# A change to a kernel

A Trainium2 kernel in raw Bass. Each change is traced through the code before it is run; then its result is given, and at the end why.

## The inputs

From the reference program:

~~~python
D_MODEL = 1024
BATCH = 1
SEQ = 256
DEPTH = 2
GRID_W = 64
CTX_LEN = 256
HEAD_DIM = 64
N_SLOTS = D_MODEL // HEAD_DIM
CONV_CH = D_MODEL // 2
CONV_W = 3
NA_HEADS = N_SLOTS // 2
NA_ROWS = 8
NA_COLS = 16
SWA_HEADS = N_SLOTS // 2
SWA_KV_HEADS = max(1, SWA_HEADS // 4)
SWA_WINDOW = 128
BLOCK = 128
DIFF_HEADS = N_SLOTS // 4
D_FF = 256 * math.ceil(8 * D_MODEL / 3 / 256)
N_EXPERTS = 8
TOP_K = 2
D_FF_EXPERT = D_FF // 2
ROPE_THETA = 10000.0
EPS = 1e-6
NEG = -1e30
N_EVEN = (DEPTH + 1) // 2
N_ODD = DEPTH // 2
NA_W = NA_HEADS * HEAD_DIM
EV_Q = 3 * CONV_CH + NA_W
EV_KV = 2 * NA_W
EV_OUT = CONV_CH + NA_W
C_Q = SWA_HEADS * HEAD_DIM
C_KV = SWA_KV_HEADS * HEAD_DIM
D_QK = DIFF_HEADS * 2 * HEAD_DIM
D_V = DIFF_HEADS * 2 * HEAD_DIM
OD_Q = C_Q + D_QK
OD_KV = 2 * C_KV + D_QK + D_V
OD_OUT = C_Q + D_V
DEPTH_2 = 1
A_HEAD_DIM = 64
A_HEADS_PER_GROUP = 4
A_GROUPS = ((128, 1), (512, 4), (2048, 16))
A_HEADS = A_HEADS_PER_GROUP * len(A_GROUPS)
B_HEADS = 8
B_NOPE = 64
def setup_inputs(seed=0):
    out = dict(first_inputs(seed))
    for name, value in second_inputs(seed + 1).items():
        if name != "x":
            out[name + "_2"] = value
    return out
def setup_inputs(seed=0):
    import zlib
    import numpy as np
    out = dict(_drawn_inputs(seed))
    spreads = {}
    factors = {'ev_q_g': 8.0,
     'ev_k_g': 8.0,
     'ev_rpb': 8.0,
     'od_cq_g': 8.0,
     'od_ck_g': 8.0,
     'od_sink': 8.0,
     'od_dq_g': 8.0,
     'od_dk_g': 5.448,
     'od_lam_q1': 3.032,
     'od_lam_k2': 5.406,
     'b_gate_2': 8.0,
     'mla_q_norm_2': 3.251,
     'od_subln_g': 3.112}
    for name, (base, spread) in spreads.items():
        noise = np.random.default_rng([zlib.crc32(name.encode()), seed]).standard_normal(out[name].shape)
        drawn = base * np.exp(spread * noise) if base else spread * noise
        out[name] = jnp.asarray(drawn.astype(out[name].dtype))
    for name, factor in factors.items():
        out[name] = (out[name] * factor).astype(out[name].dtype)
    return out
~~~

## The kernel

This version passes the check below. Parts that the changes do not touch are left out, as marked.

~~~python
import itertools
import math
from collections import Counter
from contextlib import ExitStack
import numpy as np
import concourse.bass as bass
from concourse import mybir
F32 = mybir.dt.float32
R32 = mybir.dt.float32r
U32 = mybir.dt.uint32
I32 = mybir.dt.int32
ALU = mybir.AluOpType
# ... lines 13 to 54 left out
def constants():
# ... lines 56 to 73 left out
    col = np.arange(64)
# ... lines 75 to 82 left out
    for dil in (1, 4, 16):
        masks.append((dist % dil == 0) & (dist // dil <= 64))
# ... lines 85 to 106 left out
JOINT = {
# ... lines 108 to 115 left out
    "ff_v": ("fth", "fhl", "rt", "tsq", "thl"), "ff_a": ("fsil", "fhh", "trl", "thh"),
# ... lines 117 to 126 left out
class Book:
    def __init__(self):
        self.at, self.now, self.sems, self.counting, self.by = {}, Counter(), {}, True, {}
    def did(self, name, *key, by=1):
        sem = SEM_OF.get(name, name)
        self.now[sem] += by
        if self.counting:
            assert (name, *key) not in self.at, (name, key)
            assert self.by.setdefault(sem, self.engine) == self.engine, (name, sem)
            self.at[name, *key] = sem, self.now[sem]
        assert self.at[name, *key] == (sem, self.now[sem]), (name, key)
# ... lines 138 to 155 left out
class Weight:
    def __init__(self, name, shape, at=None, turned=False):
        self.name, self.at, self.turned = name, [(0, n) for n in shape] if at is None else at, turned
    def __getitem__(self, idx):
        idx = idx if isinstance(idx, tuple) else (idx,)
        spans, out = list(self.at), []
        for span in spans:
            if isinstance(span, int):
                out.append(span)
# ... lines 165 to 167 left out
            if isinstance(want, int):
                out.append(a + want)
            else:
                lo, hi, _ = want.indices(b - a)
                out.append((a + lo, a + hi))
# ... lines 173 to 183 left out
        at = [p for p in self.at if not (isinstance(p, tuple) and isinstance(p[0], tuple))]
# ... lines 185 to 188 left out
class Packed:
    def __init__(self):
        self.start, self.size, self.blocks = {}, Counter(), {}
    def place(self, w):
        key = w.key()
        if key not in self.start:
# ... lines 195 to 200 left out
            self.blocks.setdefault(w.name, []).append(w)
# ... lines 202 to 215 left out
def _build(nc, ctx, I, cst_d, scr_d, out_d, packed):
# ... lines 217 to 219 left out
    FIRST, LAST = 16512, 229344
    def cols(name, col, n, dt=F32, parts=128):
        assert FIRST + 4 * (col + n) <= LAST, (name, col + n)
        return nc.alloc_sbuf_tensor_at(name, [parts, n], dt, offset=FIRST + 4 * col)[:, :]
    class Region:
# ... lines 225 to 228 left out
            x = cols(f"{self.name}{self.n}_", self.col, n, dt, parts)
            self.col += -(-n // 8) * 8
            return x
        def pair(self, n):
            return self(n, R32), self(n, R32)
        def some(self, count, n):
            return [self(n) for _ in range(count)]
    E0 = Region("keep", 0)
    cst = E0(NCORE)
    ident = cst[:, IDN:IDN + 128]
    H = E0(4 * D)
    h_t = [H[:, t * D:(t + 1) * D] for t in range(4)]
    VT, MODT = E0(256), E0(128)
    GMs, G16 = E0.some(2, 16), E0(128, F32, 16)
    STQ = E0(32, R32).rearrange("p (k v) -> p k v", v=4)
    GBC, SM = E0(2048), E0(384)
    EXPO = E0(8)
    SLOT0 = E0.col
    WORK = SLOT0 + 3 * 4096
    slot_raw, slot_lo, slot_hi, slot_sum = [], [], [], []
    def slot(col):
        s = len(slot_raw)
        slot_raw.append(cols(f"raw{s}_", col, 2048))
        slot_lo.append(cols(f"wlo{s}_", col, 2048, R32))
        slot_hi.append(cols(f"whi{s}_", col + 2048, 2048, R32))
        slot_sum.append(cols(f"wsum{s}_", col + 2048, 2048))
        return s
    for s in range(3):
        slot(SLOT0 + s * 4096)
    CB0 = (LAST - FIRST) // 4 - 2048
    CB = cols("silu_rows", CB0, 2048)
    PS = [ctx.enter_context(nc.psum_tensor(f"ps{i}", [128, 512], F32))[:, :] for i in range(8)]
    LA = Region("in", WORK)
    QT3, KT3 = v3(LA.pair(2048), 4), v3(LA.pair(2048), 4)
    V = LA(2048)
    V3 = V.rearrange("p (t f) -> p t f", t=4)
    XSa = LA.some(2, 1024)
    CV0 = LA.some(4, 512)
    BREV = LA.some(2, 2048)
    LB0 = LA.col
    AT4a = v3(LA.pair(4096), KT)
    TMa = LA.some(2, 512)
    GC, CUB = LA(1024), LA(516)
    GROW = [GC[:, 0:512], GC[:, 512:1024]]
    TMa.append(GROW[0])
    RP = CUB[:, 0:128]
    PTa = LA.some(2, 512)
    assert LA.col <= CB0
    XQ = [XSa[i // 2][:, (i % 2) * 512:(i % 2 + 1) * 512] for i in range(4)]
    slot_e = [slot(WORK + n) for n in (0, 4096, 14336, 18432, 22528)]
    YNT, Pa = QT3, XQ
    YNa = [BREV[0][:, t * 512:(t + 1) * 512] for t in range(2)]
    LB = Region("att", LB0)
    YC, TMPa = v3(LB.pair(2048), 4), LB.some(4, 512)
    LF = Region("ffn", WORK)
    AT4f = v3(LF.pair(4096), KT)
    LF0 = LF.col
    XSf, TMf = LF.some(4, 1024), LF.some(3, 512)
    LF.col = LF0
    HIDf = v3(LF.pair(11 * 512), 11)
    SILf, THDf = LF.some(3, 512), LF.some(3, 512)
# ... lines 290 to 296 stand in the diff
    TC, TS, LM, LP = A3(512), A3(512), A3(8), A3(128)
    CQ3, DQ3, DK3, CK3 = (v3(A3.pair(n), k) for n, k in ((1024, 4), (1024, 4), (2048, 4), (1024, 2)))
    CV = A3(512).rearrange("p (t f) -> p t f", t=4)
    DV = A3(2048).rearrange("p (t f) -> p t f", t=4)
    AT4o = v3(A3.pair(4096), KT)
    A30 = A3.col
    TMo = A3.some(3, 512)
    assert A3.col <= slot_f_end
    A3.col = A30
    XN, XR, XT, SQ = A3.some(2, 512), A3.some(4, 512), A3.some(2, 512), A3.some(2, 512)
    Po = A3.some(4, 512) + [h_t[t][:, o:o + 512] for t in (2, 3) for o in (0, 512)]
    PTo, YNo = A3.some(2, 512), A3.some(2, 512)
    M = Region("moe", WORK)
    XSP = [M.pair(1024) for _ in range(2)]
    GATE, SELM, RANK = M(16), M(16), M(16)
    LG, MX, IX, MD = M(16), M(16), M(16), M(16)
    IXu, FLG = M(16, U32), M(8, I32)
    SHR = M(16)
    MACC = M.some(2, 1024)
    M0 = M.col
    XSm = M.some(2, 1024)
    XT32 = M(2048).rearrange("p (k t) -> p k t", k=KT)
    M.col = M0
    PM = [v3(M(1024, R32), 8) for _ in range(2)]
    XG = v3(M.pair(1024), KT)
    TMG, SILm, HDm = M.some(2, 512), M.some(2, 512), M.some(2, 512)
    HT = v3(M.pair(1408), 11)
    PTm = [M(256, R32) for _ in range(2)]
    YP = M.pair(1024)
    slot_m = [slot(M.col + s * 4096) for s in range(3)]
    ROUTE = Region("route", CB0 + 2048 - 64 - NMOE)
    RW, CM = ROUTE(64).rearrange("p (k e) -> p k e", k=KT), ROUTE(NMOE)
    assert max(A3.col, M.col + 3 * 4096) <= CB0 + 2048 - 64 - NMOE
    TR = cols("piece", CB0 + 2048 - 64 - NMOE - 512, 512)
    assert M.col + 3 * 4096 <= CB0 + 2048 - 64 - NMOE - 512
    S = Region("mix", WORK)
    PG, BG = S(1024), GBC
    GA = S.some(2, 2048)
    QA, KA, VA = v3(S(1536), 6), v3(S(1536), 6), v3(S(1536), 2)
    QCT, KCT = v3(S.pair(1024), 4), v3(S.pair(512), 2)
    KPE = S(64)
    XRs, RTs, SQs = S.some(3, 512), S.some(2, 384), S.some(2, 512)
    slot_s = slot(S.col)
    S.col += 4096
    S0 = S.col
    AT2s = v3(S.pair(2048), KT)
    XSs, TMs = S.some(2, 1024), S.some(3, 512)
    S.col = S0
    OBT = v3(S.pair(1024), 4)
    S1 = S.col
    QM, KM = v3(S(2048), 8), v3(S(2048), 8)
    VM = VA.rearrange("p t f -> p (t f)")[:, 0:1024].rearrange("p (t f) -> p t f", t=2)
    QTMS = [QA.rearrange("p c t -> p (c t)")[:, t * 768:(t + 1) * 768] for t in range(2)]
    KTMS = [KA.rearrange("p c t -> p (c t)")[:, t * 768:(t + 1) * 768] for t in range(2)]
    YBs = [XRs[i] for i in range(2)]
    assert S.col <= S0 + 6144
    S.col = S0 + 6144
    OAT = v3(S.pair(512), 2)
    Ps, PTs, YA = S.some(4, 256), S.some(2, 256), S.some(2, 256)
    MSK2 = S(1536)
    S.col = S1
# ... lines 358 to 364 left out
    XSt, TMt = T.some(2, 1024), T.some(3, 512)
    T.col = T0
    HIDt = v3(T.pair(32 * 256), 32)
    RLt, YOt, JK = T.some(4, 512), T.some(2, 1024), T(512)
    slot_t = slot(T.col)
    class Tile:
        def __init__(self, src, k, n, slot, prev, gate):
            self.src, self.k, self.n, self.slot, self.prev, self.gate, self.done = src, k, n, slot, prev, gate, None
            self.sums = None
        def raw(self):
            return v3(slot_raw[self.slot][:, 0:self.k * self.n], self.k)
        def lo(self):
            return v3(slot_lo[self.slot][:, 0:self.k * self.n], self.k)
        def hi(self):
            return v3(slot_hi[self.slot][:, 0:self.k * self.n], self.k)
    TILES = []
    lent = {}
# ... lines 382 to 384 left out
    def empties(key, *events):
        if book.counting:
            emptied.setdefault(key, []).extend(events)
    xs_d = [I["x"][0, 0:128, :], I["x"][0, 128:256, :], I["ctx"][0, 0:128, :], I["ctx"][0, 128:256, :]]
    def col(name, k=0):
# ... lines 390 to 412 left out
    def row_free(p):
        return [("rt", ("o", 0), 1, 3)] if p == 5 else [("rt", ("ff2", 1), 1, 3)] if p in (10, 11) else []
# ... lines 415 to 417 left out
    NORM = {
# ... lines 419 to 423 left out
        "o": dict(after=("ff2", 1), free=[("prod", "ff2", 1, 1, 3)], xs_free=[("prod", "ff3", 1, 10, 0)], xs=XSo, tm=TMo, out=AT4o, tiles=4, mod=[
# ... lines 425 to 437 left out
    def normed_lo(N, p):
        return [("nlo", N, p, KT - 2)]
# ... lines 440 to 449 left out
    def ff_free(blk, k, back, name):
        i = blk * 11 + k - back
        return [(name, i // 11, i % 11)] if i >= 0 else []
# ... lines 453 to 461 left out
    def loaded():
        out, held = [], []
        for i, t in enumerate(TILES):
            held.append(i)
# ... lines 466 to 469 left out
    def next_tiles(at, *events):
# ... lines 471 to 473 left out
        while at["tile"] < len(TILES):
            i, t = at["tile"], TILES[at["tile"]]
            if t.gate != at["gate"] or t.slot not in at["slots"] or i >= n + at["ahead"] or (not t.sums and t.prev is not None and t.prev >= min(n - 1, busy)):
# ... lines 477 to 483 left out
    def again(e, at, taken, body):
        outer, before = at["due"], Counter(book.now)
        with e.If(taken == 1):
            at.update(due=outer.inner(), gate="again")
            body(1)
            at.update(due=outer, gate="")
# ... lines 490 to 497 left out
    def h_done(stage, t):
# ... lines 499 to 504 left out
        return [("res", stage, half, t) for half in range(2)]
# ... lines 506 to 542 left out
    def l0_units():
        out = []
        for t in range(4):
            for h in range(8):
# ... lines 547 to 561 left out
                out.append(Unit([(q, keys)], v, t, slice(h * 64, (h + 1) * 64), h == 0, h == 7, t * 8 + h, pre,
# ... lines 563 to 566 left out
    def l1_units():
        out = []
        kv = [(f, "ck", t) for t in range(4) for f in ("ohi", "olo")] + [("cv2", t) for t in range(4)]
        for t in range(2):
            for h in range(8):
# ... lines 572 to 578 left out
                out.append(Unit([(q, keys)], v, t, slice(h * 64, (h + 1) * 64), h == 0, h == 7, [t * 8 + h], pre,
                                sink=SNK[:, h:h + 1]))
        for t in range(2):
            for h in range(4):
                qk = []
                for i in range(2):
                    r = slice(i * 64, i * 64 + 64)
                    qk.append((sub(DQ3, r, h, slice(t * 128, (t + 1) * 128)),
# ... lines 587 to 591 left out
                out.append(Unit(qk, v, 2 + t, slice(h * 128, (h + 1) * 128), h == 0, h == 3, [n, n + 1], pre,
# ... lines 593 to 597 left out
    def dil_units():
# ... lines 599 to 601 left out
        for t in range(2):
            for h in range(12):
# ... lines 604 to 608 left out
                out.append(Unit([(q, keys)], v, (t, g // 2), slice(at, at + 64), h in (0, 8), h == 11, [t * 12 + h], pre))
        return out
    HEADS["a2"] = Heads(dil_units(), 3, Ps, PTs, {(t, 1): (YA[t], 2, OAT, t * 128) for t in range(2)})
    def mla_units():
# ... lines 613 to 615 left out
        for t in range(2):
            for h in range(8):
# ... lines 618 to 620 left out
                out.append(Unit([(q, keys)], v, t, slice(h * 64, (h + 1) * 64), h == 0, h == 7, [t * 8 + h], pre))
        return out
    HEADS["a3"] = Heads(mla_units(), 3, Ps, PTs, {t: (YBs[t], 4, OBT, t * 128) for t in range(2)})
    over = {
        "a0": dict(fresh=[("qhi", "k", 3), ("qlo", "k", 3)], masks=[], out_free=[]),
        "a1": dict(fresh=[("xn_v", "o", 2), ("xn_a", "o", 3), ("res", ("ff2", 1), 1, 3)], masks=[("l1",)], out_free=[]),
# ... lines 627 to 657 left out
    def tensor_program(e):
        due = Due(book)
        state = dict(tile=0, due=due, gate="", sums=iter(()), loads=None, adds=None)
        open_slots, turn_of = [0, 1, 2] + slot_e, Counter()
# ... lines 662 to 667 left out
        def use(src, k, n, gate=""):
            i = state["tile"]
            state["tile"] += 1
            if book.counting:
                s = min(state["loads"] or open_slots, key=lambda s: last_in.get(s, s - 100))
                packed.place(src)
                TILES.append(Tile(src, k, n, s, last_in.get(s), gate))
# ... lines 675 to 679 left out
        def sums(p, jj):
# ... lines 681 to 684 left out
            if book.counting:
                src = W["ada_w"][l, :, o:o + 256].t()
                packed.place(src)
                s = min(state["adds"] or open_slots, key=lambda s: last_in.get(s, s - 100))
                TILES.append(Tile(src, 2, 1024, s, last_in.get(s), ""))
# ... lines 690 to 739 left out
                    consumed(tile, "prod", *key, nt - 1)
            return bs
        def proj_by_token(key, x, nt, K, src, n, ready, ring):
            kc, tiles = 2048 // n, []
            for t in range(nt):
                b = take(ring, *key, t)
                for k in range(K):
                    if t == 0 and k % kc == 0:
                        tiles.append(use(src[k * 128:min(k + kc, K) * 128, :], min(kc, K - k), n))
# ... lines 749 to 756 left out
            consumed(tiles[-1][0], "prod", *key, nt - 1)
# ... lines 758 to 771 left out
            consumed(tile, "prod", *key, (m - 1) // per)
        def feat_halves(parts, x, m, ready, ring, between):
            held = []
            for half in range(2):
# ... lines 776 to 778 left out
                for n, (key, src, f0) in enumerate(parts):
                    if half == 0:
                        held.append((*use(src[:, f0 * 128:(f0 + m) * 128], KT, m * 128),
# ... lines 782 to 792 left out
                        consumed(tile, "prod", *key, m - 1)
# ... lines 794 to 808 left out
                                consumed(tile, "prod", "conv", *key)
# ... lines 810 to 849 left out
                                        consumed(tile, "prod", "od", kind, hf, p)
# ... lines 851 to 938 left out
                    y, nc_ = A.fin[g][:2]
                    b = take(A.ring, "fin", st, g)
                    for s, n in state["due"](("fy", st, g)):
                        e.wait_ge(s, n)
                    for c in range(nc_):
                        m = tr(b[:, c * 128:(c + 1) * 128], y[:, c * 128:(c + 1) * 128])
                    m.then_inc(*done("fin", st, g))
                if i in A.gates:
                    gate_rows(A.gates[i], A.ring)
        def head_turn(key, src, n, ready, ring="8"):
            b = take(ring, "ht", *key)
            for s, n_ in state["due"](*ready):
                e.wait_ge(s, n_)
            for c in range(n):
                m = tr(b[:, c * 128:(c + 1) * 128], src[:, c * 128:(c + 1) * 128])
            m.then_inc(*done("ht", *key))
        first = [(p, hf) for p in (0, 1) for hf in (0, 1)]
        for g, (p, hf) in enumerate(first):
            for kh in (0, 1):
                mod_product(p, hf, kh, "6")
            if g:
                mod_spread(*first[g - 1], "6")
        mod_spread(1, 1, "6")
        if book.counting:
            del open_slots[3:]
        for p in range(2):
            norm_turn("a", p)
        x4 = lambda A: (lambda k, t: sub(A, slice(None), k, slice(t * 128, (t + 1) * 128)))
        rdy = lambda N: (lambda t, k: normed(N, t // 2, k))
        w_ev = W["ev_w_in"][0]
        proj(("l0", "q"), x4(AT4a), 4, KT, w_ev[:, 1536:2048], 512, rdy("a"))
        proj(("l0", "v"), x4(AT4a), 4, KT, w_ev[:, 2560:3072], 512, rdy("a"))
        for t in range(4):
            head_turn(("q", t), XQ[t], 4, [("hn", "q", t)])
        state.update(sums=iter(SUMS[0:2]), loads=(0, 1), adds=(2,))
        proj(("l0", "k"), x4(AT4a), 4, KT, w_ev[:, 2048:2560], 512, rdy("a"))
        state["sums"] = iter(())
        for t in range(4):
            if t == 0:
                fill = convolved()
                advance(fill, 16)
            head_turn(("k", t), XQ[t], 4, [("hn", "k", t)], "o")
        advance(fill, HEADS["a0"].begun - 16)
        attend("a0", fill)
        state.update(loads=None, adds=None)
        y0 = lambda k, t: sub(YC, slice(None), k, slice(t * 128, (t + 1) * 128)) if k < 4 else \
            sub(YNT, slice(None), k - 4, slice(t * 128, (t + 1) * 128))
        r0 = lambda t, k: [("chi", k), ("clo", k)] if k < 4 else fin_done("a0", t)
        for half in range(2):
            (proj_by_token if half else proj)(("o", 0, half), y0, 4, KT, W["ev_w_out"][0][:, half * 512:half * 512 + 512],
                                              512, r0, "y" if half else "x")
        norm_turn("f", 0, "x")
        state["sums"] = iter(SUMS[12:])
        nf = lambda k: normed("f", 0, k) + normed("f", 1, k)
        for blk in range(2):
            bs = slice(blk * 1408, (blk + 1) * 1408)
            if blk == 0:
# ... lines 996 to 1003 stand in the diff
                feat(("ff3", blk, f0), AT4f, W["ffn_w3"][0][:, bs], f0, m, 512, nf, "7")
            if blk == 0:
                gate_rows(5)
            for half in range(2):
                by_token = blk and half
                (proj_by_token if by_token else proj)(
# ... lines 1010 to 1016 stand in the diff
        norm_turn("o", 1, "y")
        proj(("od", "ckv"), x4(AT4o), 4, KT, w_od[:, 1024:1280], 256, rdy("o"), "k")
        for t in range(2):
            head_turn(("cq", t), XR[t], 4, [("orot", "cq", t)], "h")
        fill = paired()
        advance(fill, HEADS["a1"].begun)
        for t in range(4):
            head_turn(("ck", t), XR[(2 + t) % 4][:, 128:384], 2, [("orot", "ck", t)], "x")
        attend("a1", fill)
        y1 = lambda k, t: sub(CQ3 if k < 4 else DQ3, slice(None), k % 4, slice(t * 128, (t + 1) * 128))
        for half in range(2):
            proj(("o", 1, half), y1, 2, KT, W["od_w_out"][0][:, half * 512:half * 512 + 512], 512,
                 lambda t, k: fin_done("a1", t if k < 4 else 2 + t), "6")
        for k0 in range(0, KT, 2):
            b = take("6", "mt", k0)
            for k in (k0, k0 + 1):
                for t in range(2):
                    for s, n in due(("mxn", t)):
                        e.wait_ge(s, n)
                    o = (k - k0) * 256 + t * 128
                    m = tr(b[:, o:o + 128], XSm[t][:, k * 128:(k + 1) * 128])
            m.then_inc(*done("mt", k0))
        bs = [take("6", "router", t) for t in range(2)]
        for k in range(KT):
            for t in range(2):
                for s, n in due(("mx_a" if k & 2 else "mx_v", k - k % 2), ("rw",)):
                    e.wait_ge(s, n)
                m = e.matmul(bs[t][:, 0:8], XT32[:, k, t * 128:(t + 1) * 128], RW[:, k, :], start=k == 0,
                             stop=k == KT - 1)
                if k == KT - 1:
                    m.then_inc(*done("router", t))
        b = take("6", "rank")
        for s, n in due(("sel",)):
            e.wait_ge(s, n)
        up, on = CM[:, UPPER:UPPER + 128], CM[:, ONES:ONES + 128]
        e.matmul(b[:, 0:8], up, SELM[:, 0:8], start=True, stop=True)
        e.matmul(b[:, 8:16], up, SELM[:, 8:16], start=True, stop=False)
        e.matmul(b[:, 8:16], on, SELM[:, 0:8], start=False, stop=True)
        e.matmul(b[:, 16:24], on, SELM[:, 0:8], start=True, stop=False)
        e.matmul(b[:, 16:24], on, SELM[:, 8:16], start=False, stop=True).then_inc(*done("rank"))
        def gather(r, ex):
            b = take("8", "gp", r, ex)
            for t in range(2):
                for s, n in state["due"](("hot", r, ex, t)):
                    e.wait_ge(s, n)
                m = tr(b[:, t * 128:(t + 1) * 128], PM[t][:, ex, :].bitcast(F32))
            m.then_inc(*done("gp", r, ex))
            for kb in range(2):
                b = take("8", "gx", r, ex, kb)
                for s, n in state["due"](*[(f, t) for f in ("mxh", "mxl") for t in range(2)]):
                    e.wait_ge(s, n)
                for j in range(4):
                    k = kb * 4 + j
                    for t in range(2):
                        for i in (1, 0):
                            m = e.matmul(b[:, j * 128:(j + 1) * 128], XSP[t][i][:, k * 128:(k + 1) * 128],
                                         PM[t][:, ex, :], start=t == 0 and i == 1, stop=t == 1 and i == 0)
                m.then_inc(*done("gx", r, ex, kb))
        def hidden(r, ex, c):
            f0, fw = CH[c]
            bs = {nm: take("8", "h" + nm, r, ex, c) for nm in ("1", "3")}
            for k0 in (0, 4):
                for nm in ("1", "3"):
                    if book.counting and (r, ex, c, k0, nm) == (0, 0, 0, 4, "3"):
                        open_slots.extend(slot_m)
                        lent.update({s: [("prod", "o", 1, 1, 1), ("res", ("o", 1), 1, 1)] for s in slot_m})
# ... lines 1083 to 1139 left out
        state["loads"] = (2, *slot_m)
        again(e, state, ask(e, state), experts)
        state["loads"] = None
        if book.counting:
            for s in slot_m:
                open_slots.remove(s)
        norm_turn("s", 0)
        w_in = W["w_in_2"]
        for n in range(6):
            if book.counting and n == 1:
                open_slots.append(slot_s)
                lent[slot_s] = [("scat", 1, 7, 1, 1)]
# ... lines 1152 to 1191 left out
        if book.counting:
            open_slots.remove(slot_s)
        norm_turn("t", 0)
        for f0 in range(0, 32, 2):
            if book.counting and f0 == 4:
                open_slots.append(slot_t)
                lent[slot_t] = [("prod", "mixo", 1, 1), ("post", "mix", 0, 1), ("post", "mix", 1, 1)]
# ... lines 1199 to 1224 left out
    def scalar_program(e):
        at = dict(tile=0, due=Due(book), gate="", ahead=2, slots={0, 1, 2, *slot_e})
        def due(*events):
            return at["due"](*events)
        def feed(*events):
            for i, t in next_tiles(at, *events):
                if t.sums:
                    continue
                for s, n in due((f"raw{t.slot}", i)):
# ... lines 1234 to 1347 left out
            norm_turned("a", p)
        def head_squares(w, t):
            feed(("prod", "l0", w, t))
            c = (4 if w == "k" else 0) + t
            for s, n in due(("prod", "l0", w, t), *([("hrd", *l0_head(c - 2))] if c > 1 else normed_lo("a", 1))):
                e.wait_ge(s, n)
            e.activation(TMa[c % 2], bank("l0", w, t), ACT.Square).then_inc(*did("hsq", w, t))
        def head_hi(w, t, dst):
            feed(("ht", w, t))
            high("qhi", (w, t), dst[0][:, :, t * 128:(t + 1) * 128], v3(XQ[t], 4), ("qsc", w, t))
        for t in range(4):
            head_squares("q", t)
        for t in range(4):
            feed(("prod", "l0", "v", t))
            if t % 2:
                for s, n in due(("prod", "l0", "v", t), ("nt", "a", 0, 6)):
                    e.wait_ge(s, n)
                e.activation(V3[:, t, :], bank("l0", "v", t), ACT.Copy).then_inc(*did("v_a", "l0", t))
                empties(("l0", "v", t), ("v_a", "l0", t))
        for t in range(4):
            head_hi("q", t, QT3)
        for s, n in due(("d_cb",)):
            e.wait_ge(s, n)
        e.activation(CB, CB, ACT.Silu).then_inc(*did("cb"))
        for t in range(4):
            head_squares("k", t)
        def convolved(i):
            for j in range(4):
                if i == CONV_AT["c", j] + 1:
                    feed(("prod", "conv", "c", j))
                    for s, n in due(("prod", "conv", "c", j), *([("cu", j - 2)] if j > 1 else [("spread", 1, 1)])):
                        e.wait_ge(s, n)
                    e.activation(GC[:, (j % 2) * 512:(j % 2 + 1) * 512], bank("conv", "c", j), ACT.Copy).then_inc(*did("cg", j))
                    empties(("conv", "c", j), ("cg", j))
                if i == CONV_AT["g", 3] + 1 + j:
                    feed(("prod", "conv", "g", 3))
                    high("chi", (j,), YC[0][:, j, :], CV0[j], ("cv", j), ("prod", "conv", "g", 3))
        at["ahead"] = 1
        convolved(-1)
        for t in range(4):
            at["ahead"] = 2 if t == 3 else 0
            head_hi("k", t, KT3)
        attend("a0", convolved)
        at["ahead"] = 2
        def norm_by_token(N, key):
            at["ahead"] = 1
            for t in range(4):
                feed(("prod", *key, 1, t))
                if t < 3:
                    norm_square(N, t)
                if t == 1:
                    norm_scale(N, 1)
            norm_turned(N, 0)
            at["ahead"] = 2
            norm_square(N, 3)
            norm_scale(N, 3)
            norm_turned(N, 1)
# ... lines 1405 to 1411 stand in the diff
                feed(("prod", "ff1", blk, f0, m - 1))
# ... lines 1413 to 1419 stand in the diff
                    empties(("ff1", blk, f0, j), ("fsil", blk, k))
                    high("fhh", (blk, k), HIDf[0][:, k, :], THDf[(blk * 11 + k) % 3], ("fth", blk, k),
                         *([("prod", "ff2", 0, 1, 3)] if blk else ()))
            for half in range(1 if blk else 2):
                for t in range(4):
                    feed(("prod", "ff2", blk, half, t))
        for s, n in due(("prod", "ff3", 1, 10, 0)):
            e.wait_ge(s, n)
        for i, nm in enumerate(("od_cq_g", "od_ck_g", "od_dq_g", "od_dk_g")):
            e.dma_start(GAIN[:, i * 64:(i + 1) * 64], I[nm].broadcast_to([128, 64])).then_inc(*did("l1", "g", i, by=16))
        for i, nm in enumerate(("od_lam_q1", "od_lam_k1", "od_lam_q2", "od_lam_k2")):
            e.dma_start(LV[:, i * 64:(i + 1) * 64], I[nm].broadcast_to([128, 64])).then_inc(*did("l1", "v", i, by=16))
        e.dma_start(SUBG, I["od_subln_g"].broadcast_to([128, 128])).then_inc(*did("l1", "sub", by=16))
        e.dma_start(SNK, I["od_sink"].broadcast_to([128, 8])).then_inc(*did("l1", "snk", by=16))
        e.dma_start(MSK, cst_d[:, SWAM:SWAM + 512]).then_inc(*did("l1", by=16))
        for s, n in due(("msum", 11, 3)):
            e.wait_ge(s, n)
        e.dma_start(CM, cst_d[:, NCORE:NCORE + NMOE]).then_inc(*did("rw", "cm", by=16))
        e.dma_start(RW, I["moe_router"][0].rearrange("(k p) e -> p k e", p=128)).then_inc(*did("rw", by=16))
        for s, n in due(("lam_s",)):
            e.wait_ge(s, n)
        e.activation(LM[:, 2:4], LM[:, 0:2], ACT.Exp).then_inc(*did("lam_e"))
        norm_by_token("o", ("ff2", 1))
        def odd_square(*key):
            w_ = 128 if key[0] == "ckv" else 512
            feed(("prod", "od", *key))
            c = ODD_UNITS.index(key)
            for s, n in due(("prod", "od", *key), *([("hrd", *ODD_UNITS[c - 2])] if c > 1 else normed_lo("o", 1))):
                e.wait_ge(s, n)
            e.activation(SQ[c % 2][:, 0:w_], bank("od", *key)[:, 0:w_], ACT.Square).then_inc(*did("hsq", *key))
        def odd_hi(kind, t, dst, n_):
            feed(("ht", kind, t))
            high("ohi", (kind, t), dst[0][:, 0:n_, t * 128:(t + 1) * 128], v3(bank("ht", kind, t)[:, 0:n_ * 128], n_),
                 ("ht", kind, t))
        def paired(i):
            for key in PAIRS:
                kind, hf, p = key
                if i == PAIR_AT[key] + 1 and kind != "dv":
                    odd_square(*key)
                if i == PAIR_AT[key] + 1 and kind == "dv" and p:
                    feed(("prod", "od", *key))
                    for s, n in due(("prod", "od", *key)):
                        e.wait_ge(s, n)
                    e.activation(DV[:, 2:4, hf * 256:hf * 256 + 256], v3(bank("od", *key), 2), ACT.Copy).then_inc(*did("dv_a", hf, p))
                    empties(("od", *key), ("dv_a", hf, p))
                if i == PAIR_AT[key] + 4 and kind != "dv":
                    feed(("ht", *key))
                    high("ohi", key, pair_out((DQ3 if kind == "dq" else DK3)[0], hf, p),
                         bank("ht", *key).rearrange("p (t c n) -> p t c n", t=2, c=2), ("ht", *key))
        for t in range(2):
            odd_square("cq", t)
        at["ahead"] = 1
        for t in range(4):
            feed(("prod", "od", "ckv", t))
        for t in range(2):
            odd_hi("cq", t, CQ3, 4)
        for t in range(4):
# ... lines 1477 to 1557 left out
        at["slots"].update(slot_m)
# ... lines 1559 to 1574 left out
        at["slots"].add(slot_s)
# ... lines 1576 to 1586 left out
        for n_ in range(6):
# ... lines 1588 to 1592 left out
            for t in range(2):
# ... lines 1594 to 1600 left out
                for s, n in due(("prod", "s", n_, t), *([("ht", "s", (c - 3) // 2, (c - 3) % 2)] if c > 2 else
                                                       normed_lo("s", 0))):
# ... lines 1603 to 1606 left out
        for g in range(2):
# ... lines 1608 to 1612 left out
            for t in range(2):
                w_ = 256 if g else 512
                for s, n in due(("prod", "lat", g, t), *([("lms", 0, t)] if g else normed_lo("s", 0))):
# ... lines 1616 to 1685 left out
        at["slots"].add(slot_t)
        for f0 in range(0, 32, 2):
            c = f0 // 2
            feed(("prod", "mlp1", f0, 0))
            for s, n in due(("prod", "mlp1", f0, 0), *([("tsq", f0 - 4)] if c > 1 else normed_lo("t", 0))):
# ... lines 1691 to 1701 left out
    def vector_program(e):
        at = dict(tile=0, due=Due(book), gate="", chain=0, ahead=2, sums=0, slots={0, 1, 2, *slot_e}, begun=None, owed=[])
        def due(*events):
            return at["due"](*events)
# ... lines 1706 to 1710 left out
        def feed(*events):
            n = max([place[event] for event in events], default=0)
            for i, t in next_tiles(at, *events):
                if t.sums:
                    at["owed"].append(i)
# ... lines 1716 to 1725 left out
        def add(n):
            i = at["owed"][0]
            if at["begun"] is None:
                at["begun"] = summed(i, TILES[i])
            for _ in range(n):
                if next(at["begun"], None) is None:
                    at["begun"] = None
                    at["owed"].pop(0)
                    return
# ... lines 1735 to 1737 left out
        def summed(i, t):
            p, jj = t.sums
            gate, nv = MODS[p][3], vectors_of(p)
            for s, n in due((f"raw{t.slot}", i), ("cb",), *gm_free(p)):
                e.wait_ge(s, n)
            for c in range(2):
                for v in range(nv):
                    k = 2 * jj + c
                    x = GM_OF[p][:, v * 8 + k:v * 8 + k + 1] if gate else MODT_OF[p][:, 2 * k + v:2 * k + v + 1]
                    junk = slot_sum[t.slot][:, (c * nv + v) % 2 * 1024:(c * nv + v) % 2 * 1024 + 1024]
                    m = e.scalar_tensor_tensor(out=junk, in0=slot_raw[t.slot][:, c * 1024:c * 1024 + 1024], scalar=1.0,
# ... lines 1749 to 2052 left out
        if at["owed"]:
            add(9)
        l0_norms("k")
        CU3 = CUB.rearrange("p (s t) -> p s t", s=2)
        two = lambda x: x.rearrange("p (s t) -> p s t", s=2)
        def convolved(i):
            for j in range(4):
                g, cv = GC[:, (j % 2) * 512:(j % 2 + 1) * 512], CV0[j]
                if i == CONV_AT["u", j] + 1:
                    taps = [VT[:, VROW["ev_conv_w"] + 4 * m + j:VROW["ev_conv_w"] + 4 * m + j + 1] for m in range(3)]
                    feed(("prod", "conv", "u", j))
                    for s, n in due(("cg", j), ("prod", "conv", "u", j), ("z_cu",), *([("cw", j - 1)] if j else [])):
                        e.wait_ge(s, n)
                    e.tensor_tensor(CU3[:, :, 1:257], two(g), two(bank("conv", "u", j)), ALU.mult).then_inc(*did("cu", j))
                    empties(("conv", "u", j), ("cu", j))
                    for s, n in due(("cu", j), ("hrd", "k", 3)):
                        e.wait_ge(s, n)
                    e.tensor_scalar(two(cv), CU3[:, :, 0:256], taps[0], None, ALU.mult).then_inc(*link())
                    for s, n in linked():
                        e.wait_ge(s, n)
                    e.scalar_tensor_tensor(out=two(cv), in0=CU3[:, :, 1:257], scalar=taps[1], in1=two(cv), op0=ALU.mult,
                                           op1=ALU.add).then_inc(*link())
                    for s, n in linked():
                        e.wait_ge(s, n)
                    e.scalar_tensor_tensor(out=two(cv), in0=CU3[:, :, 2:258], scalar=taps[2], in1=two(cv), op0=ALU.mult,
                                           op1=ALU.add).then_inc(*did("cw", j))
                if i == CONV_AT["g", j] + 1:
                    feed(("prod", "conv", "g", j))
                    for s, n in due(("cw", j), ("prod", "conv", "g", j)):
                        e.wait_ge(s, n)
                    e.tensor_tensor(cv, cv, bank("conv", "g", j), ALU.mult).then_inc(*did("cv", j))
                    empties(("conv", "g", j), ("cv", j))
                if i == CONV_AT["g", 3] + 2 + j:
                    feed(("prod", "conv", "g", 3))
                    low("clo", (j,), YC[1][:, j, :], cv, YC[0][:, j, :], ("chi", j))
        at["ahead"] = 1
        convolved(-1)
        for t in range(4):
            at["ahead"] = 2 if t == 3 else 0
            l0_turned("k", t, KT3)
        attend("a0", convolved)
        at.update(sums=4, ahead=2)
        for half in range(2):
            if half:
                for v in range(2):
                    gain("n2a", sc2, v, 3, 4)
                at["ahead"] = 1
            for t in range(4):
                feed(("prod", "o", 0, half, t))
                c = half * 4 + t
                gated(("o", 0), half, t, bank("o", 0, half, t),
                      GBC[:, (t // 2) * D + half * 512:(t // 2) * D + half * 512 + 512], TMPa[c % 4],
                      ("prod", "o", 0, half, t), *spr(2), *([("res", ("o", 0), 0, t)] if half else []))
                empties(("o", 0, half, t), ("rt", ("o", 0), half, t))
                if half and t < 3:
                    norm_scale("f", t)
        norm_turned("f", 0)
# ... lines 2110 to 2116 stand in the diff
            cosv = cst[:, ROPC:ROPC + 64].rearrange("p (i q f) -> p i q f", i=2, q=2)
            sinv = cst[:, ROPS:ROPS + 64].rearrange("p (i q f) -> p i q f", i=2, q=2)
            GN = GAIN.rearrange("p (g q h f) -> p g q h f", g=4, q=2, h=2)
            for s, n in due(("l1",), ("cst",), ("prod", "ff3", 1, 10, 0)):
                e.wait_ge(s, n)
            for g in range(4):
                sc = 0.125 if g in (0, 2) else 1.0
                for i in range(2):
                    for hh in range(2):
                        e.scalar_tensor_tensor(out=TC5[:, g, i, :, hh, :], in0=cosv[:, i], scalar=sc, in1=GN[:, g, :, hh, :],
                                               op0=ALU.mult, op1=ALU.mult)
                        m = e.scalar_tensor_tensor(out=TS5[:, g, i, :, hh, :], in0=sinv[:, i], scalar=-sc if hh == 0 else sc,
                                                   in1=GN[:, g, :, 1 - hh, :], op0=ALU.mult, op1=ALU.mult)
            m.then_inc(*did("tab"))
            e.tensor_tensor(LP[:, 0:64], LV[:, 0:64], LV[:, 64:128], ALU.mult)
            e.tensor_tensor(LP[:, 64:128], LV[:, 128:192], LV[:, 192:256], ALU.mult).then_inc(*link())
            for s, n in linked():
                e.wait_ge(s, n)
            e.tensor_reduce(LM[:, 0:2], LP.rearrange("p (a b) -> p a b", a=2), AX.X, ALU.add).then_inc(*did("lam_s"))
        for blk in range(2):
            for f0 in range(0, 11, 2):
                m = min(2, 11 - f0)
                feed(("prod", "ff1", blk, f0, m - 1))
                feed(("prod", "ff3", blk, f0, m - 1))
# ... lines 2141 to 2147 stand in the diff
                    empties(("ff3", blk, f0, j), ("fth", blk, k))
                    low("fhl", (blk, k), HIDf[1][:, k, :], th, HIDf[0][:, k, :], ("fhh", blk, k))
            if blk == 0:
                gate_rows(5)
            for half in range(2):
                if blk and half:
                    for v in range(2):
                        gain("n1b", sc1b, v, 6, 7)
                    tables()
                    at["ahead"] = 1
                for t in range(4):
                    feed(("prod", "ff2", blk, half, t))
                    before = [("res", ("ff2", blk), 0, t)] if half else [("res", ("ff2", 0), 1, t)] if blk else []
                    gated(("ff2", blk), half, t, bank("ff2", blk, half, t),
                          GBC[:, (t // 2) * D + half * 512:(t // 2) * D + half * 512 + 512], TMPf[t],
                          ("prod", "ff2", blk, half, t), *spr(5), *before)
                    empties(("ff2", blk, half, t), ("rt", ("ff2", blk), half, t))
                    if blk and half and t < 3:
                        norm_scale("o", t)
        norm_turned("o", 0)
        at["ahead"] = 2
        norm_scale("o", 3)
        norm_turned("o", 1)
        for s, n in due(("lam_e",)):
            e.wait_ge(s, n)
        e.tensor_tensor(LM[:, 4:5], LM[:, 2:3], LM[:, 3:4], ALU.subtract).then_inc(*link())
        for s, n in linked():
            e.wait_ge(s, n)
        e.tensor_scalar(LM[:, 4:5], LM[:, 4:5], LAM_INIT, None, ALU.add)
        e.tensor_scalar(SUBG, SUBG, 1.0 - LAM_INIT, None, ALU.mult).then_inc(*did("lam_u"))
        def odd_unit(*key):
            w_, c = 128 if key[0] == "ckv" else 512, ODD_UNITS.index(key)
            return w_, w_ // 64, c, [x[c % len(x)][:, 0:w_] for x in (XN, XR, XT)]
        def odd_means(*key):
            w_, nh, c, _ = odd_unit(*key)
            head_means(key, nh, 64, SQ[c % 2], SSN[c % 8])
        def odd_scale(*key):
            w_, nh, c, (xn, _, _) = odd_unit(*key)
            past = [("orot", *turned_kind(*ODD_UNITS[c - 2]))] if c > 1 else [*normed_lo("o", 1)]
            head_scale(key, bank("od", *key)[:, 0:w_], nh, 64, SSN[c % 8], xn, ("prod", "od", *key), *past)
            if key[0] != "ckv":
                empties(("od", *key), ("hn", *key))
        def odd_rotate(*key):
            w_, nh, c, (xn, xr, xt) = odd_unit(*key)
            g = dict(cq=0, ckv=1, dq=2, dk=3)[key[0]]
            heads = lambda x: x.rearrange("p (h f) -> p h f", f=64)
            wide = lambda x, n: x.rearrange("p (o f) -> p o f", o=1).broadcast_to([128, n, 64])
            past = [("ht", *turned_kind(*ODD_UNITS[c - 4]))] if c > 3 else []
            for s, n in due(("hn", *key), ("tab",), *past):
                e.wait_ge(s, n)
            if ("orp", *key) in rotated:
                pair = range(2) if len(key) == 3 else (key[1],)
                for o, t in enumerate(pair):
                    x = slice(o * w_ // len(pair), (o + 1) * w_ // len(pair))
                    m = e.tensor_tensor(heads(xr[:, x]), heads(xn[:, x]),
                                        wide(TC[:, (g * 2 + t) * 64:(g * 2 + t) * 64 + 64], nh // len(pair)), ALU.mult)
                m.then_inc(*link())
# ... lines 2205 to 2401 left out
        def scattered(r, ex):
            for t in range(2):
                for half in range(2):
# ... lines 2405 to 2409 left out
                    if r and (ex, t, half) > (0, 0, 0):
                        n = ex * 4 + t * 2 + half - 1
                        past.append(("acc", 1, n // 4, n // 2 % 2, n % 2))
# ... lines 2413 to 2454 left out
        at["slots"].update(slot_m)
# ... lines 2456 to 2464 left out
        at["slots"].add(slot_s)
# ... lines 2466 to 2623 left out
        at["slots"].add(slot_t)
        for f0 in range(0, 32, 2):
# ... lines 2626 to 2637 left out
    def gpsimd_program(e):
        at = dict(due=Due(book))
        due = at["due"]
# ... lines 2641 to 2665 left out
        def residual(stage, half, t, tmp):
            dst = h_t[t][:, half * 512:half * 512 + 512]
            for s, n in due(("rt", stage, half, t), *([("res", ("ff2", 0), half, t)] if stage == ("ff2", 1) else [])):
                e.wait_ge(s, n)
            e.tensor_tensor(dst, dst, tmp, ALU.add).then_inc(*did("res", stage, half, t))
# ... lines 2671 to 2699 left out
        for blk in range(2):
            if blk == 0:
                gate_rows(5)
            for half in range(2):
                for t in range(4):
                    residual(("ff2", blk), half, t, TMPf[t])
# ... lines 2706 to 2755 left out
    def sync_program(e):
        at = dict(tile=0, due=Due(book), gate="")
        order = loaded()
        def load_tiles(upto):
            while at["tile"] < upto and TILES[order[at["tile"]]].gate == at["gate"]:
                i = order[at["tile"]]
                t = TILES[i]
                for s, n in at["due"](*([TILES[t.prev].done] if t.prev is not None else lent.get(t.slot, []))):
# ... lines 2764 to 2766 left out
                e.dma_start(slot_raw[t.slot][:, 0:w_], src).then_inc(*did(f"raw{t.slot}", i, by=16))
                at["tile"] += 1
        load_tiles(place["prod", "l0", "q", 0] + 1)
# ... lines 2770 to 2839 left out
~~~

## The check

Each version is built for the chip and then run in the instruction-level simulator with its race detector on. The run must end, and the outputs must be finite and agree with the reference within bounds. A version can fail by a data race, a semaphore race, a deadlock, NaN or inf, wrong values, a read of memory that it has not written, or a refusal by the build. The simulator fills memory that was never written with NaN and refuses most reads of bytes that still belong to an earlier tile.

## Change 1, to the kernel above

~~~diff
--- before.py
+++ after.py
@@ -290,7 +290,10 @@
     slot_f = slot(LF.col)
     LF.col += 4096
     slot_f_end = LF.col
-    TMPf = LF.some(4, 512)
+    TMPf = SILf + THDf[0:1]
+    slot_g = slot(LF.col)
+    LF.col += 4096
+    assert LF.col <= CB0
     XSo = Region("odx", WORK + 4096).some(4, 1024)
     A3 = Region("odd", WORK)
     MSK, GAIN, LV, SNK, SUBG = A3(512), A3(256), A3(256), A3(8), A3(128)
@@ -996,8 +999,9 @@
                 feat_halves([(("ff1", 0, 0), W["ffn_w1"][0][:, bs], 0), (("ff3", 0, 0), W["ffn_w3"][0][:, bs], 0)], AT4f, 2,
                             lambda half, k: normed("f", half, k), "7", lambda: norm_turn("f", 1, "y"))
                 if book.counting:
-                    open_slots.append(slot_f)
-                    lent[slot_f] = [("prod", "o", 0, 1, 3), ("res", ("o", 0), 1, 3)]
+                    open_slots.extend((slot_f, slot_g))
+                    lent.update({s: [("prod", "o", 0, 1, 3), ("res", ("o", 0), 1, 3)] for s in (slot_f, slot_g)})
+                    state.update(loads=(0, 1, slot_f), adds=(2, slot_g))
             for f0 in range(0 if blk else 2, 11, 2):
                 m = min(2, 11 - f0)
                 feat(("ff1", blk, f0), AT4f, W["ffn_w1"][0][:, bs], f0, m, 512, nf, "7")
@@ -1010,7 +1014,8 @@
                     ("ff2", blk, half), x4(HIDf), 4, 11, W["ffn_w2"][0][bs, half * 512:half * 512 + 512], 512,
                     lambda t, k: [("fhh", blk, k), ("fhl", blk, k)], "y" if by_token else "7")
         if book.counting:
-            open_slots.remove(slot_f)
+            del open_slots[3:]
+        state.update(loads=None, adds=None)
         norm_turn("o", 0, "x")
         w_od = W["od_w_in"][0]
         proj(("od", "cq"), x4(AT4o), 2, KT, w_od[:, 0:512], 512, rdy("o"), "h")
@@ -1405,7 +1410,7 @@
         for t in range(4):
             feed(("prod", "o", 0, 0, t))
         norm_by_token("f", ("o", 0))
-        at["slots"].add(slot_f)
+        at["slots"].update((slot_f, slot_g))
         for blk in range(2):
             for f0 in range(0, 11, 2):
                 m = min(2, 11 - f0)
@@ -1413,7 +1418,8 @@
                 feed(("prod", "ff3", blk, f0, m - 1))
                 for j in range(m):
                     k = f0 + j
-                    for s, n in due(("prod", "ff1", blk, f0, j), *(ff_free(blk, k, 3, "fth")), *normed_lo("f", 1)):
+                    for s, n in due(("prod", "ff1", blk, f0, j), *(ff_free(blk, k, 3, "fth")), *normed_lo("f", 1),
+                                    *([("res", ("ff2", 0), 1, 3)] if blk else [])):
                         e.wait_ge(s, n)
                     e.activation(SILf[(blk * 11 + k) % 3], bank("ff1", blk, f0, j),
                                  ACT.Silu).then_inc(*did("fsil", blk, k))
@@ -2110,7 +2116,7 @@
         at["ahead"] = 2
         norm_scale("f", 3)
         norm_turned("f", 1)
-        at["slots"].add(slot_f)
+        at["slots"].update((slot_f, slot_g))
         def tables():
             six = lambda x: x.rearrange("p (g i q h f) -> p g i q h f", g=4, i=2, q=2, h=2)
             TC5, TS5 = six(TC), six(TS)
@@ -2141,7 +2147,8 @@
                 for j in range(m):
                     k = f0 + j
                     th = THDf[(blk * 11 + k) % 3]
-                    for s, n in due(("fsil", blk, k), ("prod", "ff3", blk, f0, j), *(ff_free(blk, k, 3, "fhl"))):
+                    for s, n in due(("fsil", blk, k), ("prod", "ff3", blk, f0, j), *(ff_free(blk, k, 3, "fhl")),
+                                    *([("res", ("ff2", 0), 1, 3)] if blk else [])):
                         e.wait_ge(s, n)
                     e.tensor_tensor(th, SILf[(blk * 11 + k) % 3], bank("ff3", blk, f0, j),
                                     ALU.mult).then_inc(*did("fth", blk, k))
~~~

### Trace

1. Hunks in order.
- `TMPf = SILf + THDf[0:1]` moves four residual pieces onto FFN scratch. `slot_g` takes the next 4096 columns, with a new assert against `CB0`.
- The tensor program opens `slot_f` and `slot_g`, lends both under one pair of events, and sets `loads=(0, 1, slot_f), adds=(2, slot_g)`.
- After the FFN, `del open_slots[3:]` and `loads=None, adds=None`.
- Scalar and vector add both slots to `at["slots"]`.
- The `fsil` and `fth` waits gain `("res", ("ff2", 0), 1, 3)` when `blk` is 1.

2. Columns relative to WORK.
- `AT4f` is 0..8192 and `HIDf` is 8192..19456.
- `SILf` is 19456..20992 and `THDf` is 20992..22528.
- `slot_f` is 22528..26624 and `slot_g` is 26624..30720.
- The new pieces are `TMPf[0]` 19456..19968, `TMPf[1]` 19968..20480, `TMPf[2]` 20480..20992 and `TMPf[3]` 20992..21504. The old `TMPf` was 26624..28672.

3. Does `assert LF.col <= CB0` hold? The sum of `A3`:
- The small buffers are 512+256+256+8+128+512+512+8+128 = 2320.
- The four pairs add 2048+2048+4096+2048, giving 12560. `CV` and `DV` add 2560, giving 15120. `AT4o` adds 8192, giving 23312.
- `XN, XR, XT, SQ` add 5120, and `Po`, `PTo`, `YNo` add 4096, giving 32528.

The older assert gives WORK+32528 <= CB0+1984-NMOE, so WORK+30720 <= CB0+176-NMOE. `CM` holds two separate 128-column blocks at `UPPER` and `ONES`, so NMOE is at least 256. The assert holds.

4. Does `slot_g` land on live data at its first load? It covers the old `TMa`, `GC`, `CUB` and `PTa` columns, 26624..30216. The loan waits for `("prod", "o", 0, 1, 3)` and the last `("o", 0)` residual, both after attention a0 and the convolution. `GROW` lies in `GC`; the body of `gate_rows` is left out, so whether `gate_rows(5)` uses it cannot be settled.

5. Is `TMPf` safe inside block 0? `gated(("ff2", 0), 0, t, ...)` on vector waits on `("prod", "ff2", 0, 0, t)`. That product contracts all eleven k under `[("fhh", blk, k), ("fhl", blk, k)]`. Each `fhh` and `fhl` follows `fth`, so every reader of `SILf` and `THDf` has completed. In half 1, `("res", ("ff2", 0), 0, t)` guards the second write.

6. Does block 1 overwrite `TMPf` too early? Scalar writes `SILf[(11 + k) % 3]`, beginning with `SILf[2]`, only after `("res", ("ff2", 0), 1, 3)`. Vector writes `THDf` after the same event. The residuals are issued in t order and count on one semaphore, so the last count covers the others. This reuse is closed.

7. Block 1's own pieces: half 0 waits on the block 0 residuals, and half 1 waits on `("res", ("ff2", 1), 0, t)`. Before half 0 is written, `("prod", "ff2", 1, 0, t)` again implies that all eleven `fhh` and `fhl` are finished. These writes are ordered too.

8. Who takes these columns after block 1? `AT4o` is a pair from 15120: high part 15120..19216, low part 19216..23312. The low part is eight rows of 512 columns, row k starting at 19216+512k. It now covers all of the new `TMPf`; the old place lay above 26624, outside it.

9. By row:
- `TMPf[2]`, 20480..20992, is row 2 columns 240..512 plus row 3 columns 0..240.
- `TMPf[3]`, 20992..21504, is row 3 columns 240..512 plus row 4 columns 0..240.

The first norm turn, p = 0, covers tokens 0 and 1, columns 0..256 of every row. Its low write therefore hits `TMPf[3]` in row 3 at 240..256 and in row 4 at 0..240.

10. What orders that write against gpsimd's read of `TMPf[3]` in `e.tensor_tensor(dst, dst, tmp, ALU.add)`? Vector order in the last half is `gated` t=0 with scale 0, t=1, t=2 with `norm_scale("o", 2)`, `gated` t=3, then directly `norm_turned("o", 0)`. The scales cover tokens 0 to 2, which need only those tokens' residuals. `norm_scale("o", 3)` stands after `norm_turned("o", 0)`.

11. Does the norm's own guard cover it? The entry is `"o": dict(after=("ff2", 1), free=[("prod", "ff2", 1, 1, 3)], ...`. That event is the tensor engine's product. The residual starts only after the later `("rt", ("ff2", 1), 1, 3)`, so the product cannot imply that its read ended.

12. Could scalar or tensor carry the order? In `norm_by_token`, scalar calls `norm_turned(N, 0)` before `norm_square(N, 3)`, the first scalar need for token 3's residual. The tensor engine runs `norm_turn("o", 0, "x")` on tokens 0 and 1. Banks are released by `empties(("ff2", blk, half, t), ("rt", ...))`, an event set by vector and not by gpsimd. The a1 entry does name `("res", ("ff2", 1), 1, 3)`, but attention comes much later. The helper bodies are left out, yet the printed `free` list was sufficient for the old address and the diff does not alter it.

13. Could the read simply be finished in time? The Trainium skill's architecture page calls the engines independent processors that synchronise only through semaphores, so vector being several instructions ahead gives no order. The low write is therefore unordered with gpsimd's read.

14. A second suspicion: `loads` makes the last `ff2` product take its three tiles (K=11, four rows each) from slots 0, 1 and `slot_f`. `TMo` at 23312..24848 lies in `slot_f` and may be used for token 0 while later tokens are still being multiplied. The waits on `tm` are left out, so this stays open.

15. Weighing. Block 1's reuse is closed by the added waits and the space by step 3. The exit from the FFN is not: vector's low write of `AT4o`, p = 0, meets gpsimd's read of `TMPf[3]` with no event between them. A race detector does not depend on which access lands first, and no cycle or refused operand was found. The forecast is a data race.

Verdict before the run: it fails with a data race (chance of passing: 7 in 100).

### Result

The version failed with a data race.

~~~text
RaceCondition: Single-core race (core 0)
WRITE(odd21__169) without proper synchronization with prior op READ(ffn15__134) which is Pool instruction #62, but this WRITE is only synchronized with Pool instructions through #61.
Prior Instruction I-20152 :  PL TensorTensor wait:S[s_res]>=16 out=[dt.float32@keep2__50_set+3584:[[4096, 128], [1, 512]]] in=[dt.float32@keep2__50_set+3584:[[4096, 128], [1, 512]], dt.float32@ffn15__134_set:[[512, 128], [1, 512]]] op=AluOpType.add  update:S[s_res]++1
Current Instruction I-17165 : DVE TensorTensor wait:S[s_norm_a]>=43 out=[dt.float32r@odd21__169_set+1024:[[4096, 128], [512, 2], [1, 256]]] in=[dt.float32@odd23__171_set:[[512, 128], [1, 512]], dt.float32@odd20__168_set+1024:[[4096, 128], [512, 2], [1, 256]]] op=AluOpType.subtract  update:S[s_norm_v]++1
~~~

## Trying a fix

Steps 9 to 12 found this fault. Pool #62 is token 3's residual, `keep2` plus 3584, reading `ffn15`, that is `TMPf[3]`; the DVE write to `odd21` plus 1024 is the low part's rows 2 and 3, ordered only through #61. Vector must await that residual.

~~~diff
--- before.py
+++ after.py
@@ -2172,4 +2172,6 @@
                     if blk and half and t < 3:
                         norm_scale("o", t)
+        for s, n in due(("res", ("ff2", 1), 1, 3)):
+            e.wait_ge(s, n)
         norm_turned("o", 0)
         at["ahead"] = 2
~~~

The wait precedes every vector write of the turn, and only the low part of `AT4o` overlaps `TMPf`. It cannot form a cycle: `gated` for token 3 is already issued on vector, and its product precedes the tensor engine's norm turn. Block 1 ran with `slot_g` before the message. A later fault, in the left-out waits or where `XT`, `SQ` and `Po` take the columns of `slot_g`, remains the main risk. Chance of passing: 85 in 100.

The patched version passed the check.

The run confirms that token 3's residual was the missing order and that no second fault was hidden behind it under the check; the patched version was not run on a chip. The patch cures the fault and keeps the change whole. It gives up the overlap of that Pool residual with vector's part of `norm_turned("o", 0)`, rows 0 and 1 included, which `TMPf[3]` does not touch. The `free` list of `"o"` is another likely place, but its use is left out.

## Why change 1 failed

Rule, from the message and the code: a write to reused columns must be ordered after the last reader has finished, here by an event that implies it. Before the change none was needed here, because `TMPf` at 26624..28672 lay outside `AT4o`. A chip could be harmed as well: Pool could add overwritten values into `h_t[3]`. This was not run on a chip.

The trace in hindsight. The trace's forecast was right. Steps 8 to 11 decided it: the row arithmetic, the token 3 residual and the `free` list. Step 9's row 3 columns 240..256 are the 16 columns that the write shares with the piece, 20992..21008.

Step 14 has a false count: "three tiles (K=11, four rows each)". With n=512, `kc` is 4, so the tiles hold 4, 4 and 3.

Steps 4, 12 and 14 touched left-out lines. The failing run settles step 12: no hidden helper carried the order. The patched version keeps `slot_g` on `GC` and `TMo` inside `slot_f`, and it passed, so neither the `GROW` doubt nor the `TMo` doubt was a fault under the check.

To carry over. When a scratch buffer is folded onto other columns, list what the next phase places there and check that each write to the old buffer's bytes is ordered, directly or through other events, after the last reader of those bytes has finished. An event of the product feeding that reader comes too early.
